# Start-up order of the position-table transpose on the vector engine, and the mask constant of the attention tables

A Trainium2 kernel in raw Bass, reviewed for correctness before it was run.

## The reference

~~~python
import jax, jax.numpy as jnp
from jax import lax
import numpy as np
D_MODEL = 1024
BATCH = 1
SEQ = 1024
DEPTH = 1
HEAD_DIM = 64
NSA_HEADS = 8
NSA_KV = 2
SWA_HEADS = 8
SWA_KV = 2
SWA_WINDOW = 128
NSA_CMP_LEN = 32
NSA_CMP_STRIDE = 16
NSA_CMP_HIDDEN = 4 * HEAD_DIM
NSA_SEL_LEN = 64
NSA_TOP_N = 16
NSA_WINDOW = 512
BLOCK_Q = 128
SEL_Q_BLOCK = 64
D_FF = 4 * D_MODEL
LN_EPS = 1e-5
NEG_INF = -1e30
FORCE_SCORE = 1e9
NSA_Q = NSA_HEADS * HEAD_DIM
NSA_KVW = NSA_KV * HEAD_DIM
SWA_Q = SWA_HEADS * HEAD_DIM
SWA_KVW = SWA_KV * HEAD_DIM
IN_SIZES = (NSA_Q, NSA_KVW, NSA_KVW, NSA_KVW, NSA_KVW, NSA_KVW, NSA_KVW, 3 * NSA_HEADS, SWA_Q, SWA_KVW, SWA_KVW, D_MODEL, D_MODEL)
IN_COLS = sum(IN_SIZES)
kernel_name = "nsa_swa_sink_hybrid_deepnorm"
def split_offsets():
    offs, acc = [], 0
    for s in IN_SIZES[:-1]:
        acc += s
        offs.append(acc)
    return offs
def layer_norm(x, g, b):
    xf = x.astype(jnp.float32)
    mu = jnp.mean(xf, -1, keepdims=True)
    var = jnp.mean(jnp.square(xf - mu), -1, keepdims=True)
    y = (xf - mu) * lax.rsqrt(var + LN_EPS)
    return (y * g.astype(jnp.float32) + b.astype(jnp.float32)).astype(x.dtype)
def alibi_slopes(n):
    return jnp.exp2(-8.0 * jnp.arange(1, n + 1, dtype=jnp.float32) / n)
def banded_attention(q, k, v, slopes, window, sinks=None):
    B, S, H, dh = q.shape
    G = k.shape[2]
    R = H // G
    nb = S // BLOCK_Q
    nprev = window // BLOCK_Q
    pad = nprev * BLOCK_Q
    def band(z):
        zp = jnp.pad(z, ((0, 0), (pad, 0), (0, 0), (0, 0))).reshape(B, nb + nprev, BLOCK_Q, G, dh)
        return jnp.concatenate([zp[:, i:i + nb] for i in range(nprev + 1)], axis=2)
    kb, vb = band(k), band(v)
    qb = q.reshape(B, nb, BLOCK_Q, G, R, dh)
    scores = jnp.einsum('bnqgrd,bnkgd->bgrnqk', qb, kb).astype(jnp.float32) * (dh ** -0.5)
    blk = jnp.arange(nb)[:, None] * BLOCK_Q
    t = blk + jnp.arange(BLOCK_Q)[None, :]
    s = blk - pad + jnp.arange((nprev + 1) * BLOCK_Q)[None, :]
    dist = t[:, :, None] - s[:, None, :]
    valid = (dist >= 0) & (dist < window) & (s[:, None, :] >= 0)
    scores = scores - slopes.reshape(G, R, 1, 1, 1) * dist
    scores = jnp.where(valid, scores, NEG_INF)
    if sinks is not None:
        sink = jnp.broadcast_to(sinks.astype(jnp.float32).reshape(1, G, R, 1, 1, 1), scores.shape[:-1] + (1,))
        probs = jax.nn.softmax(jnp.concatenate([scores, sink], -1), -1)[..., :-1]
    else:
        probs = jax.nn.softmax(scores, -1)
    out = jnp.einsum('bgrnqk,bnkgd->bnqgrd', probs.astype(v.dtype), vb)
    return out.reshape(B, S, G, R, dh)
def compress_blocks(blocks, pos, w1, w2):
    h = jax.nn.gelu(jnp.einsum('bclgd,ldf->bcgf', blocks + pos[:, None, :], w1))
    return jnp.einsum('bcgf,fd->bcgd', h, w2)
def selection_overlap(n_c, n_sel):
    ci = jnp.arange(n_c)[:, None] * NSA_CMP_STRIDE
    sj = jnp.arange(n_sel)[None, :] * NSA_SEL_LEN
    ov = jnp.minimum(ci + NSA_CMP_LEN, sj + NSA_SEL_LEN) - jnp.maximum(ci, sj)
    return jnp.clip(ov, 0, None).astype(jnp.float32) / NSA_CMP_LEN
def selected_attention(q, k, v, sel, slopes):
    B, S, G, R, dh = q.shape
    k_top = sel.shape[-1]
    nq = S // SEL_Q_BLOCK
    n_keys = k_top * NSA_SEL_LEN
    k_t = k.transpose(0, 2, 1, 3)
    v_t = v.transpose(0, 2, 1, 3)
    bi = jnp.arange(B)[:, None, None]
    gi = jnp.arange(G)[None, :, None]
    offs = jnp.arange(NSA_SEL_LEN)
    scale = dh ** -0.5
    def one_block(args):
        qb, ib, tb = args
        pos = (ib[..., None] * NSA_SEL_LEN + offs).reshape(B, G, -1)
        kg = k_t[bi, gi, pos].reshape(B, G, SEL_Q_BLOCK, n_keys, dh)
        vg = v_t[bi, gi, pos].reshape(B, G, SEL_Q_BLOCK, n_keys, dh)
        sc = jnp.einsum('bqgrd,bgqnd->bgrqn', qb, kg).astype(jnp.float32) * scale
        dist = tb[:, None] - pos.reshape(B, G, 1, SEL_Q_BLOCK, n_keys)
        sc = sc - slopes.reshape(1, G, R, 1, 1) * dist
        p = jax.nn.softmax(jnp.where(dist >= 0, sc, NEG_INF), -1)
        return jnp.einsum('bgrqn,bgqnd->bqgrd', p.astype(vg.dtype), vg)
    qs = q.reshape(B, nq, SEL_Q_BLOCK, G, R, dh).transpose(1, 0, 2, 3, 4, 5)
    ids = sel.reshape(B, G, nq, SEL_Q_BLOCK, k_top).transpose(2, 0, 1, 3, 4)
    ts = jnp.arange(S).reshape(nq, SEL_Q_BLOCK)
    out = lax.map(one_block, (qs, ids, ts))
    return out.transpose(1, 0, 2, 3, 4, 5).reshape(B, S, G, R, dh)
def nsa_attention(q, kc, vc, ks, vs, kw, vw, gates, slopes, pos_k, w1k, w2k, pos_v, w1v, w2v):
    B, S, G, R, dh = q.shape
    scale = dh ** -0.5
    n_c = (S - NSA_CMP_LEN) // NSA_CMP_STRIDE + 1
    n_sel = S // NSA_SEL_LEN
    k_top = min(NSA_TOP_N, n_sel)
    t = jnp.arange(S)
    idx = jnp.arange(n_c)[:, None] * NSA_CMP_STRIDE + jnp.arange(NSA_CMP_LEN)[None, :]
    k_cmp = compress_blocks(kc[:, idx], pos_k, w1k, w2k)
    v_cmp = compress_blocks(vc[:, idx], pos_v, w1v, w2v)
    sc = jnp.einsum('bsgrd,bcgd->bgrsc', q, k_cmp).astype(jnp.float32) * scale
    blk_end = jnp.arange(n_c) * NSA_CMP_STRIDE + NSA_CMP_LEN - 1
    c_valid = blk_end[None, :] <= t[:, None]
    has_block = (t >= NSA_CMP_LEN - 1).astype(jnp.float32)[:, None]
    p_cmp = jax.nn.softmax(jnp.where(c_valid, sc, NEG_INF), -1) * has_block
    o_cmp = jnp.einsum('bgrsc,bcgd->bsgrd', p_cmp.astype(v_cmp.dtype), v_cmp)
    imp = jnp.einsum('bgrsc,cj->bgsj', p_cmp, selection_overlap(n_c, n_sel))
    j = jnp.arange(n_sel)[None, :]
    cur = (t // NSA_SEL_LEN)[:, None]
    forced = (j == 0) | (j == cur) | (j == cur - 1)
    causal = j * NSA_SEL_LEN <= t[:, None]
    imp = jnp.where(forced, FORCE_SCORE, jnp.where(causal, imp, -FORCE_SCORE))
    _, sel = lax.top_k(imp, k_top)
    o_slc = selected_attention(q, ks, vs, sel, slopes)
    o_win = banded_attention(q.reshape(B, S, G * R, dh), kw, vw, slopes, NSA_WINDOW)
    g = jax.nn.sigmoid(gates.astype(jnp.float32)).astype(q.dtype).reshape(B, S, G, R, 3)
    return g[..., 0:1] * o_cmp + g[..., 1:2] * o_slc + g[..., 2:3] * o_win
def hybrid_mixer(u, w_in, pos_k, w1k, w2k, pos_v, w1v, w2v, sinks, w_branch_a, w_branch_b, w_out):
    B, S, _ = u.shape
    q_a, kc, vc, ks, vs, kw, vw, g_a, q_b, k_b, v_b, gate_a, gate_b = jnp.split(u @ w_in, split_offsets(), axis=-1)
    def heads(z, n):
        return z.reshape(B, S, n, HEAD_DIM)
    slopes = alibi_slopes(SWA_HEADS + NSA_HEADS)
    o_a = nsa_attention(q_a.reshape(B, S, NSA_KV, NSA_HEADS // NSA_KV, HEAD_DIM),
                        heads(kc, NSA_KV), heads(vc, NSA_KV), heads(ks, NSA_KV), heads(vs, NSA_KV),
                        heads(kw, NSA_KV), heads(vw, NSA_KV), g_a, slopes[SWA_HEADS:],
                        pos_k, w1k, w2k, pos_v, w1v, w2v)
    o_b = banded_attention(heads(q_b, SWA_HEADS), heads(k_b, SWA_KV), heads(v_b, SWA_KV),
                           slopes[:SWA_HEADS], SWA_WINDOW, sinks)
    y_a = o_a.reshape(B, S, NSA_Q) @ w_branch_a
    y_b = o_b.reshape(B, S, SWA_Q) @ w_branch_b
    merged = jax.nn.sigmoid(gate_a) * y_a + jax.nn.sigmoid(gate_b) * y_b
    return merged @ w_out
def setup_inputs(seed: int = 0) -> dict:
    key = jax.random.key(seed)
    ks = jax.random.split(key, 18)
    beta = (8.0 * DEPTH) ** -0.25
    def nrm(k, shape, scale):
        return jax.random.normal(k, shape, jnp.float32) * scale
    return {
        "x": nrm(ks[0], (BATCH, SEQ, D_MODEL), 1.0),
        "w_in": nrm(ks[1], (DEPTH, D_MODEL, IN_COLS), D_MODEL ** -0.5),
        "cmp_pos_k": nrm(ks[2], (DEPTH, NSA_CMP_LEN, HEAD_DIM), 0.02),
        "cmp_w1_k": nrm(ks[3], (DEPTH, NSA_CMP_LEN, HEAD_DIM, NSA_CMP_HIDDEN), (NSA_CMP_LEN * HEAD_DIM) ** -0.5),
        "cmp_w2_k": nrm(ks[4], (DEPTH, NSA_CMP_HIDDEN, HEAD_DIM), NSA_CMP_HIDDEN ** -0.5),
        "cmp_pos_v": nrm(ks[5], (DEPTH, NSA_CMP_LEN, HEAD_DIM), 0.02),
        "cmp_w1_v": nrm(ks[6], (DEPTH, NSA_CMP_LEN, HEAD_DIM, NSA_CMP_HIDDEN), (NSA_CMP_LEN * HEAD_DIM) ** -0.5),
        "cmp_w2_v": nrm(ks[7], (DEPTH, NSA_CMP_HIDDEN, HEAD_DIM), NSA_CMP_HIDDEN ** -0.5),
        "sink_logits": nrm(ks[8], (DEPTH, SWA_HEADS), 0.5),
        "w_branch_a": nrm(ks[9], (DEPTH, NSA_Q, D_MODEL), beta * NSA_Q ** -0.5),
        "w_branch_b": nrm(ks[10], (DEPTH, SWA_Q, D_MODEL), beta * SWA_Q ** -0.5),
        "w_out": nrm(ks[11], (DEPTH, D_MODEL, D_MODEL), beta * D_MODEL ** -0.5),
        "ln1_g": 1.0 + nrm(ks[12], (DEPTH, D_MODEL), 0.02),
        "ln1_b": nrm(ks[13], (DEPTH, D_MODEL), 0.02),
        "w_up": nrm(ks[14], (DEPTH, D_MODEL, D_FF), D_MODEL ** -0.5),
        "w_down": nrm(ks[15], (DEPTH, D_FF, D_MODEL), beta * D_FF ** -0.5),
        "ln2_g": 1.0 + nrm(ks[16], (DEPTH, D_MODEL), 0.02),
        "ln2_b": nrm(ks[17], (DEPTH, D_MODEL), 0.02),
    }
def reference(x, w_in, cmp_pos_k, cmp_w1_k, cmp_w2_k, cmp_pos_v, cmp_w1_v, cmp_w2_v, sink_logits,
              w_branch_a, w_branch_b, w_out, ln1_g, ln1_b, w_up, w_down, ln2_g, ln2_b):
    alpha = (2.0 * DEPTH) ** 0.25
    h = x
    for l in range(DEPTH):
        mix = hybrid_mixer(h, w_in[l], cmp_pos_k[l], cmp_w1_k[l], cmp_w2_k[l], cmp_pos_v[l], cmp_w1_v[l],
                           cmp_w2_v[l], sink_logits[l], w_branch_a[l], w_branch_b[l], w_out[l])
        h = layer_norm(alpha * h + mix, ln1_g[l], ln1_b[l])
        ff = jnp.square(jax.nn.relu(h @ w_up[l])) @ w_down[l]
        h = layer_norm(alpha * h + ff, ln2_g[l], ln2_b[l])
    return h
_drawn_inputs = setup_inputs
def setup_inputs(seed=0):
    import zlib
    import numpy as np
    out = dict(_drawn_inputs(seed))
    spreads = {}
    factors = {'cmp_pos_k': 8.0,
     'cmp_w1_k': 8.0,
     'cmp_w2_k': 7.933,
     'cmp_pos_v': 8.0,
     'cmp_w1_v': 3.642,
     'sink_logits': 8.0,
     'ln1_g': 2.774,
     'ln2_g': 8.172,
     'ln2_b': 8.219,
     'ln1_b': 6.667}
    for name, (base, spread) in spreads.items():
        noise = np.random.default_rng([zlib.crc32(name.encode()), seed]).standard_normal(out[name].shape)
        drawn = base * np.exp(spread * noise) if base else spread * noise
        out[name] = __import__('jax').numpy.asarray(drawn.astype(out[name].dtype))
    for name, factor in factors.items():
        out[name] = (out[name] * factor).astype(out[name].dtype)
    return out
~~~

## The kernel before

This version deadlocked:

~~~text
DeadlockException: Deadlock detected!
simulate(): machine quiescent with 7 timeline(s) still parked — deadlock:
  core 0 I-10808: parked on SemWait { wait: SyncWait { sync_type: semaphore, id: 109, ant_name: Some("x_turned1"), wait_mode: sem_ge_reg, wait_value: None, wait_reg: Some("SP_SP___fori_168_i_snap_171") }, receive_overhead_ns: 0 }
  core 0 I-2478: parked on SemWait { wait: SyncWait { sync_type: semaphore, id: 111, ant_name: Some("xh_ready1"), wait_mode: sem_ge_imm, wait_value: Some(1), wait_reg: None }, receive_overhead_ns: 7 }
  core 0 I-2480: parked on DeviceAcquire { device: Engine { engine: DVE, component: WAIT_STAGE }, role: OTHER, parts: DeviceParts { mask: 65535, mode: 0 } }
  core 0 I-489: parked on SemWait { wait: SyncWait { sync_type: semaphore, id: 125, ant_name: Some("pos_ready"), wait_mode: sem_ge_imm, wait_value: Some(1), wait_reg: None }, receive_overhead_ns: 8 }
  core 0 I-5473: parked on SemWait { wait: SyncWait { sync_type: semaphore, id: 125, ant_name: Some("pos_ready"), wait_mode: sem_ge_imm, wait_value: Some(1), wait_reg: None }, receive_overhead_ns: 12 }
  core 0 I-620: parked on SemWait { wait: SyncWait { sync_type: semaphore, id: 109, ant_name: Some("x_turned1"), wait_mode: sem_ge_imm, wait_value: Some(1), wait_reg: None }, receive_overhead_ns: 8 }
  core 0 I-622: parked on DeviceAcquire { device: Engine { engine: Activation, component: WAIT_STAGE }, role: OTHER, parts: DeviceParts { mask: 65535, mode: 0 } }
[cut]
~~~

Parts that the change does not touch are left out, as marked.

~~~python
from contextlib import ExitStack
import numpy as np
import concourse.bass as bass
from concourse import mybir
F32 = mybir.dt.float32
F32R = mybir.dt.float32r
ALU = mybir.AluOpType
ACT = mybir.ActivationFunctionType
P = 128
SEQ = 1024
D_MODEL = 1024
HEAD_DIM = 64
HEADS = 8
KV = 2
R = HEADS // KV
CMP_LEN = 32
CMP_STRIDE = 16
CMP_HIDDEN = 4 * HEAD_DIM
SWA_WINDOW = 128
NSA_WINDOW = 512
D_FF = 4 * D_MODEL
LN_EPS = 1e-5
MASKED = -1e30
ALPHA = 2.0 ** 0.25
QB = SEQ // P
KT = D_MODEL // P
HALF = 512
CB = 64
CT = CMP_LEN * HEAD_DIM // P
BRANCHES = 3
CHUNK = 2
CHUNKS = D_FF // (CHUNK * P)
KVW = KV * HEAD_DIM
COL_QA = 0
COL_KC = HEADS * HEAD_DIM
COL_VC = COL_KC + KVW
COL_KS = COL_VC + KVW
COL_VS = COL_KS + KVW
COL_KW = COL_VS + KVW
COL_VW = COL_KW + KVW
COL_GA = COL_VW + KVW
COL_QB = COL_GA + BRANCHES * HEADS
COL_KB = COL_QB + HEADS * HEAD_DIM
COL_VB = COL_KB + KVW
COL_GATE_A = COL_VB + KVW
COL_GATE_B = COL_GATE_A + D_MODEL
SLOPES = [2.0 ** (-8.0 * (i + 1) / (2 * HEADS)) for i in range(2 * HEADS)]
GELU_IN = (2.0 / np.pi) ** 0.5
def at_least(engine, sem, count):
    if not (isinstance(count, int) and count <= 0):
        engine.wait_ge(sem, count)
def attention_units():
    units, step, part, seg, block = [], 0, 0, 0, 0
    for kind, g, qb in ([("swa", g, qb) for g in range(KV) for qb in range(QB)]
                        + [(kind, g, qb) for g in range(KV) for qb in range(QB) for kind in ("slc", "wc")]):
        u = {"kind": kind, "g": g, "qb": qb, "step": step, "number": len(units), "parts": [], "blocks": []}
        if kind == "swa":
            first = max(0, qb - SWA_WINDOW // P)
            keys = (qb + 1 - first) * P
            u["parts"] = [[{"r": r, "what": "swa", "key0": first * P, "keys": keys, "score0": r * 2 * P,
                            "table0": 2 * P - keys, "at": 0} for r in range(R)]]
            u["blocks"] = [("swa", kb, (kb - first) * P) for kb in range(first, qb + 1)]
        elif kind == "slc":
            keys = (qb + 1) * P
            u["parts"] = [[{"r": r, "what": "slc", "key0": 0, "keys": keys, "score0": 0,
                            "table0": SEQ + P - keys, "at": 0}] for r in range(R)]
            u["blocks"] = [("slc", kb, kb * P) for kb in range(qb + 1)]
        else:
            first = max(0, qb - NSA_WINDOW // P)
            keys = (qb + 1 - first) * P
            width = NSA_WINDOW + P
            u["parts"] = [[{"r": r, "what": "win", "key0": first * P, "keys": keys, "score0": 0,
                            "table0": width - keys, "at": 0},
                           {"r": r, "what": "cmp", "key0": 0, "keys": CB, "score0": width,
                            "table0": 0, "at": width}] for r in range(R)]
            u["blocks"] = [("win", kb, (kb - first) * P) for kb in range(first, qb + 1)] + [("cmp", 0, width)]
        u["part0"], u["seg0"], u["block0"] = part, seg, block
        part += len(u["parts"])
        for segs in u["parts"]:
            for s in segs:
                s["number"], s["column"] = seg, seg - u["seg0"]
                seg += 1
        block += len(u["blocks"])
        u["segs"] = [s for segs in u["parts"] for s in segs]
        u["first_of_step"] = kind != "wc"
        u["last_of_step"] = kind != "slc"
        step += u["last_of_step"]
        units.append(u)
    return units, step, seg, block
def interleave(blocks, parts):
    items = [((i + 1) / (len(blocks) + 1), 1, "block", i) for i in range(len(blocks))]
    items += [((i + 0.5) / len(parts), 0, "part", i) for i in range(len(parts))] if parts else []
    return [(what, i) for _, _, what, i in sorted(items)]
def layer(nc, x, w_in, pos_k, w1_k, w2_k, pos_v, w1_v, w2_v, sinks, w_branch_a, w_branch_b, w_out,
          ln1_g, ln1_b, w_up, w_down, ln2_g, ln2_b, out):
    ctx = ExitStack()
    kb_ = 1024
    base = 16512
    def sb(name, at, shape, dt=F32):
        return nc.alloc_sbuf_tensor_at(name, shape, dt, offset=base + int(at * kb_))
    def sem(name):
        return ctx.enter_context(nc.semaphore(name))
    ident = sb("ident", 0, [P, P])
    slope_inv = sb("slope_inv", 0.5, [P, 16])
    sink_row = sb("sink_row", 0.5625, [P, HEADS])
    sink_y = sb("sink_y", 0.59375, [P, HEADS])
    eps = sb("eps", 0.625, [P, 1])
    bn = sb("bn", 0.75, [P, 2, 2, 6])
    mv = sb("mv", 0.875, [P, 2, 2])
    rstd = sb("rstd", 0.9375, [P, 2, 2])
    seen = sb("seen", 1.0, [P, 1])
    posT = sb("posT", 1.125, [P, 2 * CT])
    pos_nat = sb("pos_nat", 1.25, [2 * CT, P])
    qa = sb("qa", 2, [P, 4, SEQ])
    qb_ = sb("qb", 18, [P, 4, SEQ])
    merged = sb("merged", 2, [P, KT, SEQ])
    uh = [sb(f"uh{i}", 2 + 16 * i, [P, CHUNK, SEQ], F32R) for i in range(2)]
    ul = [sb(f"ul{i}", 10 + 16 * i, [P, CHUNK, SEQ], F32R) for i in range(2)]
    w_raw = [sb(f"w_raw{i}", 34 + 4 * i, [P, KT, P]) for i in range(2)]
    w_hi = [sb(f"w_hi{i}", 42 + 4 * i, [P, KT, P], F32R) for i in range(2)]
    w_lo = [sb(f"w_lo{i}", 50 + 4 * i, [P, KT, P], F32R) for i in range(2)]
    xh = sb("xh", 58, [P, KT, SEQ], F32R)
    xl = sb("xl", 90, [P, KT, SEQ], F32R)
    t_slc = sb("t_slc", 58, [P, SEQ + P])
    t_win = sb("t_win", 62.5, [P, NSA_WINDOW + P])
    t_swa = sb("t_swa", 65, [P, 2 * P])
    t_cmp = sb("t_cmp", 66, [P, QB, CB])
    p_slc = sb("p_slc", 68, [P, R, SEQ])
    p_wc = sb("p_wc", 84, [P, R, NSA_WINDOW + 2 * P])
    p_swa = [sb(f"p_swa{i}", 84 + 4 * i, [P, R, 2 * P]) for i in range(2)]
    pt_hi = [sb(f"pt_hi{i}", 96 + 4 * i, [P, R, P], F32R) for i in range(3)]
    pt_lo = [sb(f"pt_lo{i}", 98 + 4 * i, [P, R, P], F32R) for i in range(3)]
    q_st = [sb(f"q_st{i}", 108 + 2 * i, [P, R, P], F32R) for i in range(2)]
    o_sum = sb("o_sum", 112, [P, R, P])
    m_y = sb("m_y", 114, [P, 2, 8])
    m_neg = sb("m_neg", 114.125, [P, 2, 8])
    row_l = sb("row_l", 114.25, [P, 2, 8])
    row_s = sb("row_s", 114.375, [P, 2, 8])
    sink_e = sb("sink_e", 114.5, [P, 2, 8])
    slope_neg = sb("slope_neg", 114.625, [P, 8])
    wo_hi = sb("wo_hi", 58, [P, KT, D_MODEL], F32R)
    wo_lo = sb("wo_lo", 90, [P, KT, D_MODEL], F32R)
    hh = sb("hh", 58, [P, KT, SEQ], F32R)
    hl = sb("hl", 90, [P, KT, SEQ], F32R)
    kcs = [sb(f"kcs{i}", 122 + 4 * i, [P, SEQ]) for i in range(2 * KV)]
    cx = [sb(f"cx{i}", 138 + 8 * i, [P, CT, KV, CB]) for i in range(2)]
    cw1 = [sb(f"cw1{i}", 154 + 16 * i, [P, CT, CMP_HIDDEN]) for i in range(2)]
    cw2k = sb("cw2k", 186, [P, 2, 2, HEAD_DIM])
    cw2v = sb("cw2v", 187, [P, 2, HEAD_DIM])
    k_hi, k_lo, v_hl = {}, {}, {}
    for i, what in enumerate(("slc", "win", "swa")):
        k_hi[what] = sb(f"k_hi_{what}", 122 + 16 * i, [P, KV, SEQ], F32R)
        k_lo[what] = sb(f"k_lo_{what}", 130 + 16 * i, [P, KV, SEQ], F32R)
# ... lines 154 to 184 left out
    ps = ctx.enter_context(nc.psum_tensor("ps", [P, 8, HALF], F32))
    def wide(bank):
        return ps[:, bank:bank + 2, :].rearrange("p a b -> p (a b)")
    def tiles(bank):
        return ps[:, bank:bank + 2, :].rearrange("p a (b c) -> p (a b) c", c=P)
    SCORES, TURN, OUTS = (0, 2), (4, 5), (6, 7)
    HIDDEN_BANK, SMALL_BANK = 6, 7
    Y_A, Y_B = 4, 6
# ... lines 193 to 206 left out
    product_taken = [sem(f"product_taken{i}") for i in range(2)]
    pos_turned = sem("pos_turned")
    pos_ready = sem("pos_ready")
    kc_ready = sem("kc_ready")
    vc_ready = sem("vc_ready")
# ... lines 212 to 300 left out
    N_BEFORE_MERGE = 17
    W_COLS = {0: COL_KC, 1: COL_VC, 10: COL_KS, 11: COL_VS, 12: COL_KW, 13: COL_VW, 14: COL_KB, 15: COL_VB,
              16: COL_GA}
    GATE_USE = (9, 8)
    UP_USE = (GATE_USE[0] + KT, GATE_USE[1] + KT)
    ROW_OUT = KT // 2
# ... lines 307 to 310 left out
    def _(sp):
# ... lines 312 to 321 left out
        load_x(0, 1, 1, x_in, x_turned)
        sp.dma_start(pos_nat[0:CT, :], pos_k[0].rearrange("(t l) d -> t (l d)", l=2)).then_inc(small_in, 16)
        sp.dma_start(pos_nat[CT:2 * CT, :], pos_v[0].rearrange("(t l) d -> t (l d)", l=2)).then_inc(small_in, 16)
        load_w(0, 0, columns(w_in, W_COLS[0]))
        load_w(1, 0, columns(w_in, W_COLS[1]))
# ... lines 327 to 395 left out
    def _(pool):
# ... lines 397 to 407 left out
        pool.affine_select(out=seen[:, :], in_=seen[:, :], pattern=[[0, 1]], compare_op=ALU.is_ge,
                           fill=0.0, base=-(CMP_LEN - 1), channel_multiplier=1).then_inc(const_ready, 1)
        pool.wait_ge(pos_ready, 1)
        pool.wait_ge(kc_ready, 3)
        pool.wait_ge(product_taken[0], 1)
        pool.wait_ge(vc_ready, 3)
        pool.wait_ge(product_taken[1], 1)
        for kind in range(2):
            for g in range(KV):
                seq = kcs[2 * kind + g][:, :].rearrange("p (c t two) -> p two t c", t=CT // 2, two=2)
                for late in range(2):
                    rows = slice(late * CT // 2, (late + 1) * CT // 2)
                    pos = posT[:, kind * CT + late * CT // 2:kind * CT + (late + 1) * CT // 2]
                    pool.tensor_tensor(cx[kind][:, rows, g, 0:CB - 1], seq[:, 0, :, late:late + CB - 1],
                                       pos.unsqueeze(2).to_broadcast([P, CT // 2, CB - 1]),
                                       ALU.add).then_inc(cx_ready, 1)
        pool.wait_ge(product_done[0], GATE_USE[0])
# ... lines 425 to 432 left out
        for t, width, back in ((t_swa, 2 * P, P), (t_slc, SEQ + P, SEQ), (t_win, NSA_WINDOW + P, NSA_WINDOW)):
            pool.affine_select(out=t[:, :], in_=t[:, :], pattern=[[-1, width]], compare_op=ALU.is_ge,
                               fill=MASKED, base=back, channel_multiplier=1).then_inc(masks_ready, 1)
        pool.affine_select(out=t_cmp[:, :, :], in_=t_cmp[:, :, :], pattern=[[P, QB], [-CMP_STRIDE, CB]],
                           compare_op=ALU.is_ge, fill=MASKED, base=-(CMP_LEN - 1),
                           channel_multiplier=1).then_inc(masks_ready, 1)
        pool.wait_ge(masks_ready, 8)
        for t, width in ((t_swa, 2 * P), (t_win, NSA_WINDOW + P)):
            pool.affine_select(out=t[:, :], in_=t[:, :], pattern=[[1, width]], compare_op=ALU.is_gt,
                               fill=MASKED, base=0, channel_multiplier=-1).then_inc(masks_ready, 1)
        with pool.Fori(0, KT) as j:
            pool.wait_ge(gated, j * 2 + 2)
# ... lines 445 to 466 left out
    def _(act):
# ... lines 468 to 493 left out
        act.wait_ge(hidden_done, 1)
        act.activation(g_in[:, :], ps[:, HIDDEN_BANK, :], ACT.Copy).then_inc(hidden_copied, 1)
        act.wait_ge(gelu_step, 3)
        act.activation(g_u[:, :], g_t[:, :], ACT.Tanh, scale=float(GELU_IN)).then_inc(tanh_done, 1)
# ... lines 498 to 515 left out
        act.wait_ge(cmp_done, 1)
        act.activation(k_hi["cmp"][:, :, :], ps[:, SMALL_BANK, 0:P].rearrange("p (g c) -> p g c", g=KV),
                       ACT.Copy).then_inc(cmp_hi_ready, 1)
        act.activation(v_hl["cmp"][0:CB, 0, :, 0:HEAD_DIM],
                       ps[0:CB, SMALL_BANK, P:2 * P].rearrange("p (g d) -> p g d", g=KV),
                       ACT.Copy).then_inc(cmp_hi_ready, 1)
        values_out(vT, 1, 5)
# ... lines 523 to 554 left out
                for s in u["parts"][part]:
                    n, c = u["number"] % 2, s["column"]
                    h = R * u["g"] + s["r"]
                    act.activation(sink_e[:, n, c:c + 1], sink_row[:, h:h + 1], ACT.Exp,
                                   bias=m_neg[:, n, c:c + 1]).then_inc(sink_exp, 1)
        def turned_high(u, i):
            t = u["block0"] + i
            rows = CB if u["blocks"][i][0] == "cmp" else P
            act.wait_ge(probs_turned, t + 1)
            at_least(act, values_done, t - 2)
            act.activation(pt_hi[t % 3][0:rows, :, :], ps[0:rows, TURN[t % 2], :].rearrange("p (r q) -> p r q", r=R),
                           ACT.Copy).then_inc(pt_hi_ready, 1)
        def outputs_low(u):
            act.wait_ge(values_done, u["block0"] + len(u["blocks"]))
            at_least(act, o_ready, 2 * u["step"])
            act.activation(o_sum[0:HEAD_DIM, :, :],
                           ps[HEAD_DIM:P, OUTS[u["step"] % 2], :].rearrange("p (r q) -> p r q", r=R),
                           ACT.Copy).then_inc(o_low_ready, 1)
        act.wait_ge(product_done[0], GATE_USE[0])
        act.wait_ge(sinks_in, 16)
        stage_queries(units[0])
        exps(units[0], 0)
        for k, u in enumerate(units):
            after = units[k + 1] if k + 1 < len(units) else None
            if after and after["first_of_step"]:
                stage_queries(after)
            for what, i in interleave(u["blocks"], after["parts"] if after else []):
                if what == "part":
                    exps(after, i)
                else:
                    turned_high(u, i)
            if u["last_of_step"]:
                outputs_low(u)
        act.wait_ge(o_ready, 2 * STEPS)
        for tile in range(2):
            split_x(QB // 2, tile, tile)
        with act.Fori(1, QB // 2) as i:
            for slot in range(2):
                split_x(i + QB // 2, slot, i * 2 + slot)
        act.activation(oah[:, :, :], qa[:, :, :], ACT.Copy).then_inc(o_split_hi, 1)
        act.activation(obh[:, :, :], qb_[:, :, :], ACT.Copy).then_inc(o_split_hi, 1)
        split_w(0, GATE_USE[0])
        def merge(j):
            split_w(1, j + GATE_USE[1])
            act.wait_ge(wb_loaded, j * 32 + 32)
            at_least(act, y_done[1], j)
            act.activation(wb_hi[:, :, :], wb_raw[:, :, :], ACT.Copy).then_inc(wb_hi_ready, 1)
            for slot, sg, use in ((0, sg_a, j + GATE_USE[0]), (1, sg_b, j + GATE_USE[1])):
                act.wait_ge(product_done[slot], use + 1)
                at_least(act, merged_ready, j)
                act.activation(sg[:, :], wide(2 * slot), ACT.Sigmoid).then_inc(sg_ready[slot], 1)
                if slot == 0:
                    split_w(0, j + (GATE_USE[0] + 1))
        merge(0)
        with act.Fori(1, KT) as j:
            merge(j)
        def split_row(slot, n, hi):
            act.wait_ge(row_loaded[slot], (n + 1) * 16)
            act.activation(hi, row_raw[slot][:, :], ACT.Copy).then_inc(row_hi_ready[slot], 1)
        def stage_merged(slot, n, tile):
            at_least(act, mix_done[slot], n)
            act.activation(mst_hi[slot][:, :, :], merged[:, :, bass.ds(tile * P, P)],
                           ACT.Copy).then_inc(mst_hi_ready[slot], 1)
        def deviation(slot, count):
            act.wait_ge(var_ready, count + 1)
            act.activation(rstd[:, slot, 0:1], mv[:, slot, 1:2], ACT.Sqrt, bias=eps[:, :]).then_inc(std_ready, 1)
        act.wait_ge(merged_ready, KT)
        act.wait_ge(y_done[1], KT)
        stage_merged(0, 0, 0)
        for kt in range(KT):
            split_row(kt % 2, kt // 2, wo_hi[:, kt, :])
        stage_merged(1, 0, 1)
        with act.Fori(0, QB // 2 - 1) as i:
            for slot in range(2):
                deviation(slot, i * 2 + slot)
                stage_merged(slot, i + 1, (i + 1) * 2 + slot)
        for slot in range(2):
            deviation(slot, QB - 2 + slot)
        split_w(1, UP_USE[1])
        act.wait_ge(mix_done[1], QB // 2)
        for t in range(QB):
            act.wait_ge(h_turned, t + 1)
            act.activation(hh[:, :, t * P:(t + 1) * P], tiles(4 + 2 * (t % 2)), ACT.Copy).then_inc(hh_ready, 1)
        def relu_out(slot, c):
            act.wait_ge(product_done[slot], c + (UP_USE[slot] + 1))
            at_least(act, usq_ready[slot], c)
            act.activation(relu[slot][:, :], wide(2 * slot), ACT.Relu).then_inc(relu_ready[slot], 1)
        def hidden_high(slot, c, parity):
            act.wait_ge(usq_ready[slot], c + 1)
            at_least(act, down_done, (c - 1) * 16)
            act.activation(uh[parity][:, slot, :], usq[slot][:, :], ACT.Copy).then_inc(uh_ready[slot], 1)
        def down_weights(c):
            for slot in range(CHUNK):
                act.wait_ge(row_loaded[slot], (c + (ROW_OUT + 1)) * 16)
                at_least(act, down_done, c * 16)
                act.activation(wd_hi[slot][:, :], row_raw[slot][:, :], ACT.Copy).then_inc(row_hi_ready[slot], 1)
        def mlp_step(c, parity, ups, splits):
            down_weights(c)
            if ups:
                for slot in range(CHUNK):
                    if splits:
                        split_w(slot, c + (UP_USE[slot] + 2))
                    relu_out(slot, c + 1)
                for slot in range(CHUNK):
                    hidden_high(slot, c + 1, 1 - parity)
        for slot in range(CHUNK):
            split_w(slot, UP_USE[slot] + 1)
            relu_out(slot, 0)
        for slot in range(CHUNK):
            hidden_high(slot, 0, 0)
        mlp_step(0, 0, True, True)
        mlp_step(1, 1, True, True)
        with act.Fori(1, CHUNKS // 2 - 1) as i:
            mlp_step(i * 2, 0, True, True)
            mlp_step(i * 2 + 1, 1, True, True)
        mlp_step(CHUNKS - 2, 0, True, False)
        mlp_step(CHUNKS - 1, 1, False, False)
        for t in range(QB):
            deviation(t % 2, QB + t)
    @block.vector
    def _(dve):
        def split_x(n, slot, tile):
            dve.wait_ge(xh_ready[slot], n + 1)
            cols = bass.ds(tile * P, P)
            dve.tensor_tensor(xl[:, :, cols], tiles(4 + 2 * slot), xh[:, :, cols],
                              ALU.subtract).then_inc(xl_ready[slot], 1)
        def split_w(slot, n):
            dve.wait_ge(w_hi_ready[slot], n + 1)
            dve.tensor_tensor(w_lo[slot][:, :, :], w_raw[slot][:, :, :], w_hi[slot][:, :, :],
                              ALU.subtract).then_inc(w_lo_ready[slot], 1)
        split_x(0, 0, 0)
        split_x(0, 1, 1)
        with dve.Fori(1, QB // 2) as i:
            for slot in range(2):
                split_x(i, slot, i * 2 + slot)
        dve.wait_ge(pos_turned, 1)
        dve.tensor_copy(posT[:, :], ps[:, SMALL_BANK, 0:2 * CT]).then_inc(pos_ready, 1)
        split_w(0, 0)
        split_w(1, 0)
        split_w(0, 1)
        dve.wait_ge(product_done[1], 1)
        for g in range(KV):
            rows = slice(g * HEAD_DIM, (g + 1) * HEAD_DIM)
            dve.tensor_copy(kcs[KV + g][0:HEAD_DIM, :], wide(2)[rows, :]).then_inc(vc_ready, 1)
            dve.tensor_copy(kcs[KV + g][HEAD_DIM:P, 0:SEQ - 1],
                            wide(2)[rows, 1:SEQ]).then_inc(vc_ready if g == 0 else product_taken[1], 1)
        with dve.Fori(0, 4) as j:
            split_w(1, j + 1)
            dve.wait_ge(product_done[1], j + 2)
            dve.tensor_copy(qb_[:, j, :], wide(2)).then_inc(product_taken[1], 1)
            split_w(0, j + 2)
        dve.wait_ge(hidden_copied, 1)
        dve.tensor_tensor(g_t[:, :], g_in[:, :], g_in[:, :], ALU.mult).then_inc(gelu_step, 1)
        dve.wait_ge(gelu_step, 1)
        dve.tensor_scalar(g_t[:, :], g_t[:, :], 0.044715, 1.0, ALU.mult, ALU.add).then_inc(gelu_step, 1)
        dve.wait_ge(gelu_step, 2)
        dve.tensor_tensor(g_t[:, :], g_t[:, :], g_in[:, :], ALU.mult).then_inc(gelu_step, 1)
        dve.wait_ge(tanh_done, 1)
        dve.tensor_scalar(g_u[:, :], g_u[:, :], 1.0, 0.5, ALU.add, ALU.mult).then_inc(gelu_step, 1)
        dve.wait_ge(gelu_step, 4)
        dve.tensor_tensor(g_out[:, :, :, :, :].rearrange("p a b g c -> p (a b g c)"), g_u[:, :], g_in[:, :],
                          ALU.mult).then_inc(gelu_ready, 1)
        def keys_low(what, slot, number):
            dve.wait_ge(kv_hi_ready, 4 * number + 4)
            for g in range(KV):
                rows = slice(g * HEAD_DIM, (g + 1) * HEAD_DIM)
                for to in range(2):
                    last = dve.tensor_tensor(k_lo[what][to * HEAD_DIM:(to + 1) * HEAD_DIM, g, :], wide(2 * slot)[rows, :],
                                             k_hi[what][rows, g, :], ALU.subtract)
                    last.then_inc(product_taken[slot] if g and to else kv_lo_ready, 1)
        def values_low(what, number):
            dve.wait_ge(v_hi_ready, 2 * number + 2)
            for g in range(KV):
                dve.tensor_tensor(v_hl[what][:, :, g, HEAD_DIM:P], tiles(4)[:, :, g * HEAD_DIM:(g + 1) * HEAD_DIM],
                                  v_hl[what][:, :, g, 0:HEAD_DIM], ALU.subtract).then_inc(v_lo_ready, 1)
        split_w(1, 5)
        keys_low("slc", 0, 0)
        split_w(0, 6)
        dve.wait_ge(cmp_hi_ready, 2)
        dve.tensor_tensor(k_lo["cmp"][:, :, :], ps[:, SMALL_BANK, 0:P].rearrange("p (g c) -> p g c", g=KV),
                          k_hi["cmp"][:, :, :], ALU.subtract).then_inc(cmp_lo_ready, 1)
        dve.tensor_tensor(v_hl["cmp"][0:CB, 0, :, HEAD_DIM:P],
                          ps[0:CB, SMALL_BANK, P:2 * P].rearrange("p (g d) -> p g d", g=KV),
                          v_hl["cmp"][0:CB, 0, :, 0:HEAD_DIM], ALU.subtract).then_inc(cmp_lo_ready, 1)
        split_w(1, 6)
        keys_low("win", 0, 1)
        values_low("slc", 0)
        split_w(0, 7)
        split_w(1, 7)
        keys_low("swa", 0, 2)
        values_low("win", 1)
        split_w(0, 8)
        values_low("swa", 2)
        dve.wait_ge(const_ready, 19)
        dve.wait_ge(sinks_in, 16)
        dve.tensor_tensor(sink_y[:, :], sink_row[:, :], slope_inv[:, 0:HEADS], ALU.mult).then_inc(consts_done, 1)
        dve.wait_ge(gate_ready, 1)
        cmp_gates = gate[:, 0, :].rearrange("p (h b) -> p h b", b=BRANCHES)[:, :, 0]
        dve.tensor_scalar(cmp_gates, cmp_gates, seen[:, :], None, ALU.mult).then_inc(consts_done, 1)
        dve.wait_ge(consts_done, 2)
        def stage_queries(u):
            step = u["step"]
            for r in range(R):
                rows = slice((r % 2) * HEAD_DIM, (r % 2 + 1) * HEAD_DIM)
                other = slice((1 - r % 2) * HEAD_DIM, (2 - r % 2) * HEAD_DIM)
                dve.wait_ge(q_hi_ready, R * step + r + 1)
                dve.scalar_tensor_tensor(
                    out=q_st[step % 2][other, r, :],
                    in0=heads_out(u)[rows, 2 * u["g"] + r // 2, u["qb"] * P:(u["qb"] + 1) * P],
                    scalar=float(np.float32(HEAD_DIM ** -0.5 / slope(u, {"r": r}))), in1=q_st[step % 2][rows, r, :],
                    op0=ALU.mult, op1=ALU.subtract).then_inc(q_lo_ready, 1)
        def maxima(u, part):
            p = probs(u)
            n = u["number"] % 2
            at_least(dve, probs_turned, u["buffer_free"])
            dve.wait_ge(scores_done, u["part0"] + part + 1)
            slot = SCORES[(u["part0"] + part) % 2]
            segs = u["parts"][part]
            for s in segs:
                c = s["column"]
                start = sink_y[:, R * u["g"] + s["r"]:R * u["g"] + s["r"] + 1] if u["kind"] == "swa" else -3e38
                dve.tensor_tensor_reduce(out=p[:, s["r"], s["at"]:s["at"] + s["keys"]],
                                         in0=wide(slot)[:, s["score0"]:s["score0"] + s["keys"]],
                                         in1=table(u, s), scale=1.0, scalar=start, op0=ALU.add, op1=ALU.max,
                                         accum_out=m_y[:, n, c:c + 1]).then_inc(row_max, 1)
            for s in segs:
                c = s["column"]
                dve.wait_ge(row_max, s["number"] + 1)
                dve.tensor_scalar(m_neg[:, n, c:c + 1], m_y[:, n, c:c + 1], -slope(u, s), None,
                                  ALU.mult).then_inc(shift_ready, 1)
        def scales(u):
            n = u["number"] % 2
            count = len(u["segs"])
            dve.wait_ge(exp_done, u["seg0"] + count)
            total = row_l[:, n, 0:count]
            if u["kind"] == "swa":
                dve.wait_ge(sink_exp, R * (u["step"] + 1))
                dve.tensor_tensor(total, total, sink_e[:, n, 0:count], ALU.add).then_inc(scale_step, 1)
                S[0] += 1
                dve.wait_ge(scale_step, S[0])
            dve.reciprocal(row_s[:, n, 0:count], total).then_inc(scale_step, 1)
            S[0] += 1
            dve.wait_ge(scale_step, S[0])
            if u["kind"] != "swa":
                gates = gate[:, u["qb"], R * BRANCHES * u["g"]:R * BRANCHES * (u["g"] + 1)]
                gates = gates.rearrange("p (r b) -> p r b", b=BRANCHES)
                if u["kind"] == "slc":
                    dve.tensor_tensor(row_s[:, n, 0:R], row_s[:, n, 0:R], gates[:, :, 1],
                                      ALU.mult).then_inc(scale_step, 1)
                    S[0] += 1
                else:
                    pairs = row_s[:, n, 0:2 * R].rearrange("p (r b) -> p r b", b=2)
                    for b, branch in ((0, 2), (1, 0)):
                        dve.tensor_tensor(pairs[:, :, b], pairs[:, :, b], gates[:, :, branch],
                                          ALU.mult).then_inc(scale_step, 1)
                        S[0] += 1
                dve.wait_ge(scale_step, S[0])
            p = probs(u)
            for s in u["segs"]:
                row = p[:, s["r"], s["at"]:s["at"] + s["keys"]]
                dve.tensor_scalar(row, row, row_s[:, n, s["column"]:s["column"] + 1], None,
                                  ALU.mult).then_inc(probs_ready, 1)
        def turned_low(u, i):
            t = u["block0"] + i
            rows = CB if u["blocks"][i][0] == "cmp" else P
            dve.wait_ge(pt_hi_ready, t + 1)
            dve.tensor_tensor(pt_lo[t % 3][0:rows, :, :], ps[0:rows, TURN[t % 2], :].rearrange("p (r q) -> p r q", r=R),
                              pt_hi[t % 3][0:rows, :, :], ALU.subtract).then_inc(pt_lo_ready, 1)
        def outputs(u):
            dve.wait_ge(o_low_ready, u["step"] + 1)
            both = ps[0:HEAD_DIM, OUTS[u["step"] % 2], :].rearrange("p (a b q) -> p b a q", b=2, q=P)
            low = o_sum[0:HEAD_DIM, :, :].rearrange("p (a b) q -> p b a q", b=2)
            for odd in range(2):
# ... lines 828 to 830 left out
        S = [0]
# ... lines 832 to 871 left out
        STEPS_OF_NORM = 3
# ... lines 873 to 909 left out
        def add_down(c, q):
            dve.wait_ge(down_done, c * 16 + (q + 1))
            cols = acc[:, q // 2, (q % 2) * HALF:(q % 2 + 1) * HALF]
            dve.tensor_tensor(cols, cols, ps[:, 4 + q % 4, :], ALU.add).then_inc(down_added, 1)
        def mlp_step(c, parity, ups, splits):
            for slot in range(CHUNK):
# ... lines 916 to 941 left out
    def _(pe):
# ... lines 943 to 948 left out
        def product(slot, n, hi, lo, taken):
            pe.wait_ge(w_lo_ready[slot], n + 1)
            at_least(pe, product_taken[slot], taken)
            for k in range(KT):
                for p, (w, a) in enumerate(((w_hi, hi), (w_hi, lo), (w_lo, hi))):
                    for half in range(2):
                        last = pe.matmul(ps[:, 2 * slot + half, :], w[slot][:, k, :],
                                         a[:, k, half * HALF:(half + 1) * HALF],
                                         start=(k == 0 and p == 0), stop=(k == KT - 1 and p == 2))
            last.then_inc(product_done[slot], 1)
        pe.wait_ge(const_ready, 1)
        pe.wait_ge(small_in, 32)
        pe.transpose(ps[:, SMALL_BANK, 0:2 * CT], pos_nat[:, :], ident[0:2 * CT, 0:2 * CT]).then_inc(pos_turned, 1)
        turn_x(0, 0)
        pe.wait_ge(pos_ready, 1)
        turn_x(0, 1)
        with pe.Fori(1, QB // 2) as i:
# ... lines 966 to 977 left out
        for kind in range(2):
            for f in range(2):
                col = (2 * kind + f) * P
                for t in range(CT):
                    last = pe.matmul(ps[:, HIDDEN_BANK, col:col + P], cw1[kind][:, t, f * P:(f + 1) * P],
                                     cx[kind][:, t, :, :].rearrange("p g c -> p (g c)"),
                                     start=(t == 0), stop=(t == CT - 1))
        last.then_inc(hidden_done, 1)
        product(0, 5, xh, xl, 5)
        pe.wait_ge(gelu_ready, 1)
        for f in range(2):
            pe.matmul(ps[:, SMALL_BANK, 0:P], cw2k[:, f, :, :].rearrange("p a d -> p (a d)"),
                      g_out[:, 0, f, :, :].rearrange("p g c -> p (g c)"), start=(f == 0), stop=(f == 1))
        for g in range(KV):
            for f in range(2):
                last = pe.matmul(ps[0:CB, SMALL_BANK, P + g * HEAD_DIM:P + (g + 1) * HEAD_DIM],
                                 g_out[:, 1, f, g, :], cw2v[:, f, :], start=(f == 0), stop=(f == 1))
        last.then_inc(cmp_done, 1)
# ... lines 996 to 1025 left out
        def turn_probs(u, i):
# ... lines 1027 to 1031 left out
            for r in range(R):
                last = pe.transpose(ps[0:rows, TURN[t % 2], r * P:(r + 1) * P], probs(u)[:, r, at:at + rows],
                                    ident[:, :])
            last.then_inc(probs_turned, 1)
        def weigh_values(u, i):
# ... lines 1037 to 1044 left out
            for n, pt in enumerate((pt_hi, pt_lo)):
                last = pe.matmul(ps[:, OUTS[u["step"] % 2], :], v_hl[what][0:rows, kb, u["g"], :],
                                 pt[t % 3][0:rows, :, :].rearrange("p r q -> p (r q)"),
                                 start=(first and n == 0), stop=(last_block and n == 1))
# ... lines 1049 to 1081 left out
        def merge(j):
# ... lines 1083 to 1088 left out
            for side, (bank, hi, lo) in enumerate(((Y_A, oah, oal), (Y_B, obh, obl))):
                for k in range(4):
                    for p, (w, a) in enumerate(((wb_hi, hi), (wb_hi, lo), (wb_lo, hi))):
                        for half in range(2):
                            last = pe.matmul(ps[:, bank + half, :], w[:, 4 * side + k, :],
                                             a[:, k, half * HALF:(half + 1) * HALF],
                                             start=(k == 0 and p == 0), stop=(k == 3 and p == 2))
# ... lines 1096 to 1099 left out
        def mix(n, slot):
            pe.wait_ge(mst_lo_ready[slot], n + 1)
            at_least(pe, z_ready[slot], n)
            for k in range(KT):
                for p, (a, w) in enumerate(((mst_hi, wo_hi), (mst_hi, wo_lo), (mst_lo, wo_hi))):
                    for half in range(2):
                        last = pe.matmul(ps[:, 2 * slot + half, :], a[slot][:, k, :],
                                         w[:, k, half * HALF:(half + 1) * HALF],
                                         start=(k == 0 and p == 0), stop=(k == KT - 1 and p == 2))
# ... lines 1109 to 1127 left out
        def down(c, parity):
# ... lines 1129 to 1131 left out
            for q in range(16):
# ... lines 1133 to 1137 left out
                for f in range(CHUNK):
                    for p, (a, w) in enumerate(((uh, wd_hi), (uh, wd_lo), (ul, wd_hi))):
                        last = pe.matmul(ps[:, 4 + q % 4, :], a[parity][:, f, tile * P:(tile + 1) * P],
                                         w[f][:, half * HALF:(half + 1) * HALF],
                                         start=(f == 0 and p == 0), stop=(f == CHUNK - 1 and p == 2))
# ... lines 1143 to 1160 left out
_INS = ["x", "w_in", "cmp_pos_k", "cmp_w1_k", "cmp_w2_k", "cmp_pos_v", "cmp_w1_v", "cmp_w2_v", "sink_logits",
        "w_branch_a", "w_branch_b", "w_out", "ln1_g", "ln1_b", "w_up", "w_down", "ln2_g", "ln2_b"]
def kernel(**inputs):
# ... lines 1164 to 1167 left out
    args = [nc.dram_tensor(name, a.shape, mybir.dt.from_np(a.dtype), kind="ExternalInput").ap()
            for name, a in arrays.items()]
    args.append(nc.dram_tensor("out_h", (1, SEQ, D_MODEL), F32, kind="ExternalOutput").ap())
# ... lines 1171 to 1173 left out
~~~

## The change

The previous version stopped because the tensor engine waited for `posT` to leave PSUM while the vector engine was still waiting for the second x tile. The change makes the copy of `posT` the vector engine's first work, so bank 7 is free before the second x tile is turned into banks 6 and 7. The mask value becomes a negative power of two, so that its product with any head's slope is exact and a fully masked compression row cancels to zero before the exponential.

~~~diff
--- before.py
+++ after.py
@@ -19,9 +19,9 @@
 SWA_WINDOW = 128
 NSA_WINDOW = 512
 D_FF = 4 * D_MODEL
 LN_EPS = 1e-5
-MASKED = -1e30
+MASKED = -2.0 ** 100
 ALPHA = 2.0 ** 0.25
 QB = SEQ // P
 KT = D_MODEL // P
 HALF = 512
@@ -681,15 +681,15 @@
         def split_w(slot, n):
             dve.wait_ge(w_hi_ready[slot], n + 1)
             dve.tensor_tensor(w_lo[slot][:, :, :], w_raw[slot][:, :, :], w_hi[slot][:, :, :],
                               ALU.subtract).then_inc(w_lo_ready[slot], 1)
+        dve.wait_ge(pos_turned, 1)
+        dve.tensor_copy(posT[:, :], ps[:, SMALL_BANK, 0:2 * CT]).then_inc(pos_ready, 1)
         split_x(0, 0, 0)
         split_x(0, 1, 1)
         with dve.Fori(1, QB // 2) as i:
             for slot in range(2):
                 split_x(i, slot, i * 2 + slot)
-        dve.wait_ge(pos_turned, 1)
-        dve.tensor_copy(posT[:, :], ps[:, SMALL_BANK, 0:2 * CT]).then_inc(pos_ready, 1)
         split_w(0, 0)
         split_w(1, 0)
         split_w(0, 1)
         dve.wait_ge(product_done[1], 1)
~~~

## The check

The check is the build for the chip, then a run in the instruction-level simulator with its race detector on. The run must end, and the outputs must be finite and agree with the reference within bounds. The ways it can end:

A. it passes
B. a data race: two accesses to the same memory (SBUF, PSUM or DRAM) that nothing orders, a PSUM bank conflict among them
C. a semaphore race: a wait that different increments can meet, or an increment or clear that is not ordered with a wait and can change what the wait sees
D. deadlock or hang: instructions wait on each other for ever, whether the build finds the cycle, the simulator stops, or the run times out
E. NaN or inf turns up in an output or on the way
F. wrong values: finite, but they differ from the reference by more than the check allows
G. a read of memory that was never written or still holds another tile's data, or an access out of bounds
H. the build refuses the kernel: no space, an operand or instruction that the hardware rules do not allow, or a check of the builder such as low-precision accumulation
I. the chip stops the program with an error

## The review, before the run

**The old cycle.** PE runs the pos transpose, `turn_x(0, 0)`, `pe.wait_ge(pos_ready, 1)`, `turn_x(0, 1)`. DVE ran `split_x(0, 1, 1)`, which needs `xh_ready1`, before it signalled `pos_ready`. ACT needed `x_turned1`, which PE had not yet given. The dump matches this: DVE on `xh_ready1`, ACT and SP on `x_turned1`, two engines on `pos_ready`.

Now DVE first waits for `pos_turned`. That needs only `const_ready` 1 from Pool and `small_in` 32 from two DMAs of 16. In the dump SP is already inside a later loop and two queues wait at `pos_ready`, so PE had passed its constant and load waits. No new dependency on DVE appears, and the cycle is gone.

**Bank 7 (`SMALL_BANK`).**
- PE writes columns 0 to 31, and DVE reads them after `pos_turned`.
- PE writes banks 6 and 7 again only after `pos_ready`, and `turn_x(0, 0)` uses banks 4 and 5. Ordered, with no collision.
- `posT` occupies 1.125 to 1.25 KiB, beside `pos_nat` and not over it. Pool reads it after `pos_ready`.

**Next possible stall: products.**
- Slot 0: DVE runs `split_w(0, n)` for n = 0 to 5 before the gelu, so `product(0, 5, xh, xl, 5)` finds `w_lo_ready[0]` = 6. The kc product and the four qa products account for `product_taken[0]` = 5.
- Slot 1: one increment from vc and four from qb give 5.
- vc gives three `vc_ready` and one `product_taken[1]`, exactly what Pool waits for.
- The gelu chain counts 1, 2, 3 (ACT tanh), then 4. No cycle.
- Up-projection: splits reach `UP_USE + 15`, which is 16 chunks.
- `down_done` thresholds `c * 16` and `(c - 1) * 16` fit one `wd_hi` buffer and two `uh` buffers.

**Reused SBUF.** `t_*` and `p_*` lie over `xh`. Pool waits for `product_done[0]` = 9, the last of 17 in-order products. `k_hi`/`k_lo` for slc lie over `kcs`; Pool's reads precede `cx_ready`, the hidden matmuls and product 5. `k_hi`/`k_lo` for win lie over `cx`, read by the hidden matmuls before a later product.

**Attention buffers.** `pt_hi[t % 3]` waits for `values_done` t − 2, so block t − 3 is consumed. DVE reads each TURN bank only after `pt_hi_ready`, and OUTS only after `o_low_ready`, so ACT and DVE do not share a bank at one time in the visible code.

**PSUM groups.** The four hidden groups share bank 6, and the cmp groups share bank 7. Each finishes before the next `start`. The Trainium skill's PSUM page says such a start clears flags over the bank and keeps data, so finished columns survive.

**Mask numerics.** For t < 31 every cmp column is masked. Scores divided by slope are many orders below 2^75, so the table sum rounds to exactly −2^100. `m_neg` is then exactly 2^100 · slope, because scaling an fp32 slope by a power of two is exact. ACT computes slope · y + `m_neg`. The skill's page "ScalarE: Activation LUTs" describes this as one fused multiply-add with a single rounding, so it gives 0 and exp gives 1. The row sums to 64, and the gate multiplied by `seen` makes it 0. With −1e30 and an irrational slope, the rounding residue could have reached exp as a huge number.

Partly masked rows give exp of about −1e27 or lower, which is 0. The start value −3e38 stays below the mask. Column 63 is always masked, since 16·63 + 31 = 1039 > 1023.

**Semantics.** `k_top` is min(16, 16), so selection is plain causal attention, as the slc units do. Gate columns 1, 2 and 0 match slc, win and cmp.

**Least trusted.** The code after the first x tiles did not run in the preceding version, and much of it is not shown: the PE unit loop and DVE's lines 832 to 909. The memset of the `cx` pad column is not shown either. A mismatch of order between ACT's `interleave` and the DVE and PE loops would stall, and a missing free-buffer wait would be a race. Nothing visible contradicts the counts.

Chances: A 0.57, B 0.11, C 0.04, D 0.12, E 0.04, F 0.07, G 0.03, H 0.01, I 0.01.

Forecast: A.

## The result

The version passed the check.

## Why

**The start-up cycle.** In the preceding version, PE's code ran the pos transpose, `turn_x(0, 0)`, `pe.wait_ge(pos_ready, 1)`, `turn_x(0, 1)`. DVE's code ran `split_x(0, 0, 0)`, `split_x(0, 1, 1)`, the x loop, and only then the copy that increments `pos_ready`. So PE waited for DVE's copy, DVE waited on `xh_ready1` in `split_x(0, 1, 1)`, ACT waited on `x_turned1`, and that increment stood behind PE's wait. The dump shows these semaphores, with the DVE and Activation wait stages backed up.

The change puts `dve.wait_ge(pos_turned, 1)` and the `tensor_copy` to `posT` ahead of both splits. Their only input is PE's transpose, which stands before any PE wait on DVE. It needs `const_ready` 1 and `small_in` 32, and the earlier dump shows queues already at `pos_ready`, past that point. The earlier deadlock and this pass, taken together, decide this part.

The margin is one call. The copy could stand after `split_x(0, 0, 0)`, since the first tile's turn comes before PE's wait (not run). After `split_x(0, 1, 1)` the cycle is back.

**Bank 7.** `SMALL_BANK` holds the transposed positions in columns 0 to 31, and slot 1's x tile uses banks 6 and 7 through `tiles(4 + 2 * slot)`. `pos_turned` orders PE's write before DVE's read, and `pos_ready` orders that read before `turn_x(0, 1)`. Dropping PE's wait would also have broken the cycle, but the second tile could then be written over `posT`'s source before the copy (not run).

**Counts after the start.** DVE splits slot 0 for n = 0, 1 and then `j + 2` for four trips, so `w_lo_ready[0]` reaches 6 before the gelu and the `w_lo_ready` wait of `product(0, 5, xh, xl, 5)` is met. The vc copies give three `vc_ready` and one `product_taken[1]`, which is what Pool's waits ask for. Too few increments there would have stopped the run.

**The mask.** A compression row with t < 31 is masked in every column. Adding a score that is tiny beside 2^75 leaves −2^100. `m_neg` is 2^100 times the fp32 slope, which is exact because only the exponent moves. A fused slope · y + `m_neg` is then 0, exp gives 1, and 64 columns sum to 64. The gate multiplied by `seen` removes the row.

With −1e30 and a slope such as 2^−4.5, `m_neg` is a rounded product. A fused add could leave a residue near 2^70. A positive residue makes exp infinite; a negative one makes the sum 0 and its reciprocal infinite, and the zero gate turns that into NaN. Rounding the product before the add would hide this.

**Not settled.** The preceding version never reached the attention, and no run uses the old constant with the new order. The pass therefore shows that −2^100 works, not that it was needed. The safety of the omitted PE unit loop, the pad column of `cx` and DVE's later loops rests on the pass alone.

## On a chip

The Trainium skill's page "ScalarE: Activation LUTs" reports the affine step as one fused multiply-add with a single rounding, which supports the exact zero on a chip, and it measures exp off by up to 165 ULP. How the chip rounds a copy into `F32R`, on which the high and low splits rest, is settled by nothing shown.

## The review in hindsight

The review was right. The deciding step was following the moved wait back to its source: "That needs only `const_ready` 1 from Pool and `small_in` 32 from two DMAs of 16", together with reading the old dump as proof that these waits had already been met. It then checked that bank 7 stays ordered by `pos_turned` and `pos_ready`.

It also worked out the second part of the change instead of taking it as cosmetic, and confirmed that a power of two makes `m_neg` exact. It described the old constant's danger only as a residue that "could have reached exp as a huge number". A negative residue is as bad, through a zero sum and an infinite reciprocal times a zero gate. This does not affect the forecast.

The 0.12 left on D was fair, since the later loops had not run before and part of them was not printed.

## What to carry to other kernels

When a deadlock is repaired by moving an operation earlier in one engine's queue, list what the moved wait needs and confirm that none of it lies behind a wait for something which that same engine does later in its queue. Then check that the semaphores still order the shared PSUM bank in both directions.

The old dump tells which waits had already been met, but says nothing of code past the stop. Where a masked row is meant to cancel to zero before an exponential, check that the mask times each scale is exact in fp32, because a fused multiply-add exposes the rounding of a product computed separately.
